# Reordering of independent steps on ScalarE and VectorE in the projection phase and the recurrence phase

A Trainium2 kernel in raw Bass, reviewed for correctness before it was run.

## The reference

~~~python
import jax, jax.numpy as jnp
from jax import lax
import numpy as np
D_MODEL = 1024
BATCH = 1
SEQ = 2048
DEPTH = 1
CHUNK = 64
NORM_EPS = 1e-6
L2_EPS = 1e-6
CONV_WIDTH = D_MODEL // 2
CONV_K = 3
HGRN_HEADS = 4
HGRN_DK = 128
HGRN_DV = 128
HGRN_WIDTH = HGRN_HEADS * HGRN_DK
GDN_QK_HEADS = 4
GDN_V_HEADS = 8
GDN_DK = 128
GDN_DV = 128
GDN_CONV_K = 4
GDN_QK_WIDTH = GDN_QK_HEADS * GDN_DK
GDN_V_WIDTH = GDN_V_HEADS * GDN_DV
N_BRANCHES = 3
IN_SPLITS = (CONV_WIDTH, CONV_WIDTH, CONV_WIDTH, CONV_WIDTH,
             HGRN_WIDTH, HGRN_WIDTH, HGRN_HEADS * HGRN_DV, HGRN_HEADS * HGRN_DV,
             GDN_QK_WIDTH, GDN_QK_WIDTH, GDN_V_WIDTH, GDN_V_HEADS, GDN_V_HEADS, GDN_V_WIDTH,
             N_BRANCHES * D_MODEL)
IN_COLS = sum(IN_SPLITS)
MIN_F = 1e-30
kernel_name = "hybrid_conv_hgrn2_gdn_gated_merge"
def rmsnorm(x, w):
    xf = x.astype(jnp.float32)
    y = xf * lax.rsqrt(jnp.mean(xf * xf, axis=-1, keepdims=True) + NORM_EPS)
    return (y * w.astype(jnp.float32)).astype(x.dtype)
def head_rmsnorm(o, w):
    return o * lax.rsqrt(jnp.mean(o * o, axis=-1, keepdims=True) + NORM_EPS) * w.astype(jnp.float32)
def l2norm(x):
    return x * lax.rsqrt(jnp.sum(x * x, axis=-1, keepdims=True) + L2_EPS)
def masked_exp(diff, mask):
    return jnp.where(mask, jnp.exp(jnp.where(mask, diff, 0.0)), 0.0)
def causal_dwconv(x, w):
    k = w.shape[0]
    return lax.conv_general_dilated(
        x, w[:, None, :].astype(x.dtype), window_strides=(1,), padding=((k - 1, 0),),
        dimension_numbers=('NWC', 'WIO', 'NWC'), feature_group_count=x.shape[-1])
def to_chunks(x, heads):
    b, s, hd = x.shape
    return x.reshape(b, s // CHUNK, CHUNK, heads, hd // heads).transpose(0, 3, 1, 2, 4)
def scalar_chunks(x):
    b, s, h = x.shape
    return x.reshape(b, s // CHUNK, CHUNK, h).transpose(0, 3, 1, 2)
def from_chunks(o):
    b, h, n, l, d = o.shape
    return o.transpose(0, 2, 3, 1, 4).reshape(b, n * l, h, d)
def hgrn2_chunked(q, k, v, log_f):
    g = jnp.cumsum(log_f, axis=-2)
    g_last = g[..., -1:, :]
    q_inter = q * jnp.exp(g)
    k_state = k * jnp.exp(g_last - g)
    causal = jnp.tril(jnp.ones((CHUNK, CHUNK), dtype=bool))[:, :, None]
    mv = lambda a: jnp.moveaxis(a, 2, 0)
    def step(state, inp):
        qc, kc, vc, gc, qi, ks, gl = inp
        diff = gc[..., :, None, :] - gc[..., None, :, :]
        decay = masked_exp(diff, causal)
        scores = jnp.einsum('bhtk,bhtsk,bhsk->bhts', qc, decay, kc)
        o = jnp.einsum('bhts,bhsv->bhtv', scores, vc) + jnp.einsum('bhtk,bhkv->bhtv', qi, state)
        state = jnp.exp(gl)[..., 0, :, None] * state + jnp.einsum('bhsk,bhsv->bhkv', ks, vc)
        return state, o
    b, h = q.shape[0], q.shape[1]
    s0 = jnp.zeros((b, h, q.shape[-1], v.shape[-1]), jnp.float32)
    _, o = lax.scan(step, s0, (mv(q), mv(k), mv(v), mv(g), mv(q_inter), mv(k_state), mv(g_last)))
    return jnp.moveaxis(o, 0, 2)
def gated_delta_chunked(q, k, v, log_a, beta):
    g = jnp.cumsum(log_a, axis=-1)
    g_last = g[..., -1]
    diff = g[..., :, None] - g[..., None, :]
    strict = jnp.tril(jnp.ones((CHUNK, CHUNK), dtype=bool), -1)
    causal = jnp.tril(jnp.ones((CHUNK, CHUNK), dtype=bool))
    decay_strict = masked_exp(diff, strict)
    decay_causal = masked_exp(diff, causal)
    kb = k * beta[..., None]
    m = jnp.einsum('bhntk,bhnsk->bhnts', k, kb) * decay_strict
    eye = jnp.eye(CHUNK, dtype=jnp.float32)
    rhs = jnp.concatenate([v, k * jnp.exp(g)[..., None]], axis=-1)
    sol = lax.linalg.triangular_solve(eye + m, rhs, left_side=True, lower=True, unit_diagonal=True)
    u, w = sol[..., :v.shape[-1]], sol[..., v.shape[-1]:]
    a_qk = jnp.einsum('bhntk,bhnsk->bhnts', q, kb) * decay_causal
    q_inter = q * jnp.exp(g)[..., None]
    k_state = kb * jnp.exp(g_last[..., None] - g)[..., None]
    mv = lambda a: jnp.moveaxis(a, 2, 0)
    def step(state, inp):
        uc, wc, aqk, qi, ks, gl = inp
        e = uc - jnp.einsum('bhlk,bhkv->bhlv', wc, state)
        o = jnp.einsum('bhlk,bhkv->bhlv', qi, state) + jnp.einsum('bhts,bhsv->bhtv', aqk, e)
        state = jnp.exp(gl)[..., None, None] * state + jnp.einsum('bhlk,bhlv->bhkv', ks, e)
        return state, o
    b, h = q.shape[0], q.shape[1]
    s0 = jnp.zeros((b, h, q.shape[-1], v.shape[-1]), jnp.float32)
    _, o = lax.scan(step, s0, (mv(u), mv(w), mv(a_qk), mv(q_inter), mv(k_state), mv(g_last)))
    return jnp.moveaxis(o, 0, 2)
def setup_inputs(seed: int = 0) -> dict:
    key = jax.random.key(seed)
    ks = jax.random.split(key, 16)
    f32 = jnp.float32
    nrm = lambda k, shape, scale: jax.random.normal(k, shape, f32) * scale
    dt = jnp.exp(jax.random.uniform(ks[7], (DEPTH, GDN_V_HEADS), f32, np.log(1e-3), np.log(1e-1)))
    return {
        "x": nrm(ks[0], (BATCH, SEQ, D_MODEL), 1.0),
        "norm_w": 1.0 + nrm(ks[1], (DEPTH, D_MODEL), 0.02),
        "w_in": nrm(ks[2], (DEPTH, D_MODEL, IN_COLS), D_MODEL ** -0.5),
        "b_gate": nrm(ks[3], (DEPTH, N_BRANCHES * D_MODEL), 0.1),
        "conv_a": nrm(ks[4], (DEPTH, CONV_K, CONV_WIDTH), CONV_K ** -0.5),
        "conv_c": nrm(ks[5], (DEPTH, GDN_CONV_K, 2 * GDN_QK_WIDTH + GDN_V_WIDTH), GDN_CONV_K ** -0.5),
        "a_log": jnp.log(jax.random.uniform(ks[6], (DEPTH, GDN_V_HEADS), f32, 1.0, 16.0)),
        "dt_bias": dt + jnp.log(-jnp.expm1(-dt)),
        "lower_bounds": nrm(ks[8], (DEPTH, HGRN_WIDTH), 0.5),
        "hgrn_norm_w": 1.0 + nrm(ks[9], (DEPTH, HGRN_DV), 0.02),
        "gdn_norm_w": 1.0 + nrm(ks[10], (DEPTH, GDN_DV), 0.02),
        "w_out_a": nrm(ks[11], (DEPTH, CONV_WIDTH, D_MODEL), CONV_WIDTH ** -0.5),
        "w_out_b": nrm(ks[12], (DEPTH, HGRN_HEADS * HGRN_DV, D_MODEL), (HGRN_HEADS * HGRN_DV) ** -0.5),
        "w_out_c": nrm(ks[13], (DEPTH, GDN_V_WIDTH, D_MODEL), GDN_V_WIDTH ** -0.5),
        "w_o": nrm(ks[14], (DEPTH, D_MODEL, D_MODEL), D_MODEL ** -0.5),
        "final_norm_w": 1.0 + nrm(ks[15], (D_MODEL,), 0.02),
    }
def reference(x, norm_w, w_in, b_gate, conv_a, conv_c, a_log, dt_bias, lower_bounds,
              hgrn_norm_w, gdn_norm_w, w_out_a, w_out_b, w_out_c, w_o, final_norm_w):
    f32 = jnp.float32
    bsz, seq = x.shape[0], x.shape[1]
    split_idx = tuple(int(s) for s in np.cumsum(IN_SPLITS)[:-1])
    p = jax.nn.softmax(lower_bounds.astype(f32), axis=0)
    lbs = jnp.cumsum(p, axis=0) - p[0]
    for l in range(DEPTH):
        h = rmsnorm(x, norm_w[l])
        proj = jnp.einsum('bsd,dc->bsc', h, w_in[l])
        (a_b, a_c, a_x, a_z, b_q, b_f, b_i, b_z,
         c_q, c_k, c_v, c_beta, c_a, c_z, g_all) = jnp.split(proj, split_idx, axis=-1)
        gates = jax.nn.sigmoid(g_all + b_gate[l]).reshape(bsz, seq, N_BRANCHES, D_MODEL)
        y_a = a_b * causal_dwconv(a_c * a_x, conv_a[l]) * jax.nn.silu(a_z)
        y_a = jnp.einsum('bsc,cd->bsd', y_a, w_out_a[l])
        lb = lbs[l].reshape(1, HGRN_HEADS, 1, 1, HGRN_DK)
        qb = to_chunks(jax.nn.silu(b_q.astype(f32)) * HGRN_DK ** -0.5, HGRN_HEADS)
        fz = to_chunks(b_f.astype(f32), HGRN_HEADS)
        f_gate = lb + (1.0 - lb) * jax.nn.sigmoid(fz)
        log_f = jnp.log(jnp.maximum(f_gate, MIN_F))
        kb = 1.0 - f_gate
        vb = to_chunks(b_i.astype(f32), HGRN_HEADS)
        o_b = from_chunks(hgrn2_chunked(qb, kb, vb, log_f))
        y_b = head_rmsnorm(o_b, hgrn_norm_w[l]).reshape(bsz, seq, -1) * jax.nn.silu(b_z.astype(f32))
        y_b = jnp.einsum('bsc,cd->bsd', y_b.astype(x.dtype), w_out_b[l])
        qkv = jax.nn.silu(causal_dwconv(jnp.concatenate([c_q, c_k, c_v], axis=-1), conv_c[l])).astype(f32)
        qc, kc, vc = jnp.split(qkv, (GDN_QK_WIDTH, 2 * GDN_QK_WIDTH), axis=-1)
        rep = GDN_V_HEADS // GDN_QK_HEADS
        qc = jnp.repeat(l2norm(qc.reshape(bsz, seq, GDN_QK_HEADS, GDN_DK)), rep, axis=2) * GDN_DK ** -0.5
        kc = jnp.repeat(l2norm(kc.reshape(bsz, seq, GDN_QK_HEADS, GDN_DK)), rep, axis=2)
        beta = jax.nn.sigmoid(c_beta.astype(f32))
        log_a = -jnp.exp(a_log[l].astype(f32)) * jax.nn.softplus(c_a.astype(f32) + dt_bias[l].astype(f32))
        o_c = gated_delta_chunked(
            to_chunks(qc.reshape(bsz, seq, -1), GDN_V_HEADS), to_chunks(kc.reshape(bsz, seq, -1), GDN_V_HEADS),
            to_chunks(vc, GDN_V_HEADS), scalar_chunks(log_a), scalar_chunks(beta))
        y_c = head_rmsnorm(from_chunks(o_c), gdn_norm_w[l]).reshape(bsz, seq, -1) * jax.nn.silu(c_z.astype(f32))
        y_c = jnp.einsum('bsc,cd->bsd', y_c.astype(x.dtype), w_out_c[l])
        merged = gates[:, :, 0] * y_a + gates[:, :, 1] * y_b + gates[:, :, 2] * y_c
        x = x + jnp.einsum('bsd,de->bse', merged, w_o[l])
    return rmsnorm(x, final_norm_w)
_drawn_inputs = setup_inputs
def setup_inputs(seed=0):
    import zlib
    import numpy as np
    out = dict(_drawn_inputs(seed))
    spreads = {}
    factors = {'norm_w': 3.089,
     'b_gate': 3.016,
     'hgrn_norm_w': 8.0,
     'gdn_norm_w': 8.0,
     'final_norm_w': 2.861}
    for name, (base, spread) in spreads.items():
        noise = np.random.default_rng([zlib.crc32(name.encode()), seed]).standard_normal(out[name].shape)
        drawn = base * np.exp(spread * noise) if base else spread * noise
        out[name] = __import__('jax').numpy.asarray(drawn.astype(out[name].dtype))
    for name, factor in factors.items():
        out[name] = (out[name] * factor).astype(out[name].dtype)
    return out
~~~

## The kernel before

This version passed the check below.

Parts that the change does not touch are left out, as marked.

~~~python
from contextlib import ExitStack
import concourse.bass as bass
from concourse import mybir
F32 = mybir.dt.float32
F32R = mybir.dt.float32r
I32 = mybir.dt.int32
ALU = mybir.AluOpType
ACT = mybir.ActivationFunctionType
P = 128
LEVELS = P.bit_length() - 1
BLK = 512
EPS = 1e-6
MIN_F = 1e-30
F_SPLIT = 2.0 ** -60
NEG_HALF = -0.5
TABLES = "natural_log_exp_and_others"
SILU_TABLES = "silu_and_others"
SIGMOID_TABLES = "sigmoid_and_others"
class Dims:
    def __init__(self, x, w_in, w_out_a, w_out_b, w_out_c):
        self.seq, self.d = x.shape[1], x.shape[2]
        self.cols = w_in.shape[2]
# ... lines 23 to 107 left out
class Constants:
    def __init__(self, nc, dm, io, keep, c):
        self.nc, self.dm, self.io, self.keep, self.rows = nc, dm, io, keep, vector_rows(dm)
        self.vec = c.enter_context(nc.sbuf_tensor("vec", [P, P], F32))
        self.low = c.enter_context(nc.sbuf_tensor("low", [P, 4, dm.hh], F32))
        sem = lambda n: c.enter_context(nc.semaphore("c_" + n))
# ... lines 114 to 168 left out
def norm_and_transpose(nc, dm, io, keep, h_dram, front):
    rows = vector_rows(dm)
    K, V = dm.kt, dm.vh
    HK, T = K // 2, dm.win
    first = 2 * BLK // P
    per = BLK // P
    XIN, XN, HT, SETS = 4, 3, 2, 3
    bh, bl = front["h_high"], front["h_low"]
    assert T == 2 * first
    with ExitStack() as c:
        sb = lambda n, s, d=F32: c.enter_context(nc.sbuf_tensor(n, s, d))
# ... lines 180 to 188 left out
        ps = [c.enter_context(nc.psum_tensor(f"ps_h{i}", [P, BLK], F32)) for i in range(2 * SETS)]
        ps_s = [c.enter_context(nc.psum_tensor(f"ps_s{i}", [P, BLK], F32)) for i in range(2)]
        sem = lambda n: c.enter_context(nc.semaphore("n_" + n))
# ... lines 192 to 396 left out
BASE = 4
SUB = 1 << BASE
# ... lines 399 to 402 left out
def project(nc, dm, io, keep, front, h_dram, s_dram, y_dram, g_dram):
# ... lines 404 to 406 left out
    SB, HK = dm.seq // (2 * BLK), K // 2
# ... lines 408 to 421 left out
    N = len(pairs)
    assert N % SB == 0
    last_of = [sb * (N // SB) + N // SB - 1 for sb in range(SB)]
    kind = [x[2] for x in pairs]
    def before(p):
        return p - 1 if p > 0 and p - 1 not in last_of else None
    product_no, form_no = {}, {}
    for p in range(N):
        q = before(p)
        for of, j in ((p, P1), (q, P4), (p, P2), (q, P3), (p, P6), (p, P5), (p, P7)):
            if of is not None:
                product_no[of, j] = len(product_no) + 1
        if p in last_of:
            for j in (P4, P3):
                product_no[p, j] = len(product_no) + 1
# ... lines 437 to 446 left out
    RING = 4
# ... lines 448 to 462 left out
    with ExitStack() as c:
        sb_ = lambda n, s, d=F32: c.enter_context(nc.sbuf_tensor(n, s, d))
# ... lines 465 to 476 left out
        T, V = dm.win, dm.vh
        z = free_ap(t3[:], 0, [[T * V, 6], [1, T * V]])
        bank = lambda n: c.enter_context(nc.psum_tensor(n, [P, BLK], F32))
        X, Y, Z = ([bank(f"p_{n}{i}") for i in range(2)] for n in "xyz")
        E = [c.enter_context(nc.psum_tensor(f"p_e{i}", [P, 4, P], F32)) for i in range(2)]
# ... lines 482 to 486 left out
        def sem(n):
            own_sems.append(nc.alloc_semaphore("p_" + n))
# ... lines 489 to 522 left out
        dve_lows = (P1, (P7, 0), P2, P6, P5, (P7, 1), P4, P3)
        assert all((p - 1) % 2 == 0 and kind[p] == kind[p - 1] == "gate" for p in last_of)
        def halves(j):
            return (j[0], slice(HK // 2 * j[1], HK // 2 * (j[1] + 1))) if isinstance(j, tuple) else (j, slice(0, HK))
# ... lines 527 to 552 left out
        with nc.Block() as block:
            @block.sync
            def _(sp):
# ... lines 556 to 562 left out
                def load_block(sb, n):
                    if n in b_free:
                        sp.wait_ge(prod, product_no[last_of[sb - 1], b_free[n]])
                    else:
                        sp.wait_ge(posted, len([p for p in posted_of if p <= last_of[sb - 1]]))
                    k, t = b_block[n]
                    sp.dma_start(b_place[n], h_dram[HK * k:HK * k + HK, :, (2 * sb + t) * BLK:(2 * sb + t + 1) * BLK].rearrange("k p n -> p k n")
# ... lines 570 to 587 left out
                def first_keys():
                    sp.wait_ge(posted, posted_of.index(begin - 1) + 1)
                    for r in range(RING):
                        sp.wait_ge(out_done[r], 16 * len([n for n in range(len(results)) if n % RING == r and results[n][0] <= last_of[0]]))
                    sp.dma_start(qk.rearrange("p a (b n) -> p (a b) n", n=P), s_dram[tiles["q"]:tiles["q"] + 2 * dm.qh, :, 0:P].rearrange("t p n -> p t n")
                                 ).then_inc(keys_in, 16)
# ... lines 594 to 620 left out
                for p in range(N):
                    q = before(p)
                    own = [x for x in results if x[0] == q]
                    first = 2 if q is not None and kind[q] == "forget" else 0
                    if p in last_of and p + 1 < N:
                        sb, late = pairs[p][0] + 1, [x for x in results if x[0] == p]
                        for x in own[:2]:
# ... lines 628 to 658 left out
                    for x in own[first:]:
                        store(x)
                    if p + 3 in last_of and p + 4 < N:
                        load_block(pairs[p][0] + 1, "b11")
                    if p == begin + 2:
# ... lines 664 to 694 left out
            def _(pe):
                def product(p, j, to, opens):
                    pe.wait_ge(low, form_no[p, j])
                    if p - 1 in last_of:
                        sb = pairs[p][0]
                        if sb > 0:
# ... lines 701 to 731 left out
                for p in range(N):
# ... lines 733 to 751 left out
                    product(p, P7, X[p % 2], False)
                    if p in last_of:
                        c21(p)
                        c12_last(p)
            @block.scalar
            def _(act):
# ... lines 758 to 766 left out
                def token_high(sb, j):
                    of, _ = halves(j)
                    exact, high_, _ = split_parts(j)
                    act.wait_ge(prod, product_no[last_of[sb - 1], of])
                    if of in of_block:
                        act.wait_ge(b_in[of_block[of]], 16 * sb)
# ... lines 773 to 825 left out
                def finish_mid(q):
# ... lines 827 to 829 left out
                    elif kind[q] == "forget":
                        logs_of(q, 0)
                def finish_late(q):
                    if kind[q] == "conv":
                        silu_conv((q, 1, 1))
# ... lines 835 to 851 left out
                def first_norms():
                    nc.scalar.preload_act_table_set(TABLES)
                    for g in range(2):
                        rn = t3[:, g, :]
                        act.wait_ge(sq_sum, g + 1)
                        fn(rn, E[g][:].rearrange("p a n -> p (a n)"), ACT.Ln, bias=keep["eps"][:, 0:1]).then_inc(rn_made, 1)
                        act.wait_ge(rn_made, 2 * g + 1)
                        fn(rn, rn, ACT.Exp, scale=NEG_HALF).then_inc(rn_made, 1)
                    nc.scalar.preload_act_table_set(SIGMOID_TABLES)
                def first_decays_between():
                    nc.scalar.preload_act_table_set(TABLES)
                    act.wait_ge(qk_made, 2)
                    for g in range(2):
                        act.wait_ge(gb_sum, g + 1)
                        fn(four(dec0, g), E[g][:], ACT.Exp).then_inc(dec_made, 1)
                    nc.scalar.preload_act_table_set(SIGMOID_TABLES)
                def first_blocks():
                    act.wait_ge(x_set, 1)
                    act.wait_ge(aq_made, 2)
                    fn(inverse, begun["X"][:], ACT.Copy).then_inc(x_banked, 1)
                def first_inverses():
                    act.wait_ge(x_step, x_steps)
                    fn(begun["XI"][:], inverse, ACT.Copy).then_inc(xi_made, 1)
                    fn(begun["XT"][:], free_ap(inverse, 0, [[1, SUB], [SUB, SUB]]), ACT.Copy).then_inc(xi_made, 1)
                def third_copy(p):
                    act.wait_ge(prod, product_no[p, P7])
                    if p > 0:
                        act.wait_ge(c22, p)
                    fn(u3[:], X[p % 2][:], ACT.Copy).then_inc(u3_ready, 1)
                opening = {begin + 3: first_squares, begin + 4: first_norms, begin + 6: first_decays_between,
                           N - 1: first_blocks}
                act.sem_inc(high, 1)
                for j in (P2, P6, P5, P7):
                    high_part(0, j)
                act.wait_ge(tail_v, 3)
                fn(z[:, 1, :], z[:, 0, :], ACT.Exp, scale=-1.0).then_inc(tail_a, 1)
                fn(z[:, 4, :], z[:, 3, :], ACT.Exp).then_inc(tail_a, 1)
                fn(keep["a_log"][:], keep["a_log"][:], ACT.Exp).then_inc(tail_a, 1)
                act.wait_ge(tail_a, 2)
                fn(z[:, 5, :], z[:, 4, :], ACT.Ln, bias=1.0).then_inc(tail_a, 1)
                nc.scalar.preload_act_table_set(SILU_TABLES)
                for p in range(N):
                    q, more = before(p), p + 1 < N
                    act.wait_ge(prod, product_no[p, P1])
                    if p > 0:
                        act.wait_ge(c11, p)
                    fn(m1[:], X[p % 2][:], ACT.Copy).then_inc(m1_ready, 1)
                    if more:
                        high_part(p + 1, P1)
                    if p - 1 in last_of:
                        finish_late(p - 1)
                        finish_last(p - 1)
                    if p in last_of and more:
                        token_high(pairs[p][0] + 1, P1)
                    if q is not None:
                        finish_early(q)
                        if q in x_by_act:
                            from_x(q)
                    high_part(p, P4)
                    if more:
                        high_part(p + 1, P2)
                    high_part(p, P3)
                    after_switch = p - 2 in last_of
                    if q is not None and not after_switch:
                        finish_mid(q)
                    if p in opening:
                        opening[p]()
                    act.wait_ge(prod, product_no[p, P6])
                    if p >= 2:
                        act.wait_ge(c12, p - 1)
                    fn(u2[:, p % 2, :], X[p % 2][:], ACT.Copy).then_inc(u2_ready, 1)
                    if p - 1 in last_of:
                        token_high(pairs[p][0], P4)
                        third_copy(p)
                        token_high(pairs[p][0], P3)
                    if more:
                        high_part(p + 1, P6)
                    if q is not None and not after_switch:
                        finish_late(q)
                    if more:
                        high_part(p + 1, P5)
                    if p - 1 in last_of:
                        nc.scalar.preload_act_table_set(SILU_TABLES)
                    else:
                        third_copy(p)
                    if after_switch:
                        finish_mid(q)
                        finish_late(q)
                    if not more:
                        first_inverses()
                    if p in last_of and more:
                        for j in (P5, (P7, 0), P2, P6):
                            token_high(pairs[p][0] + 1, j)
                    if more:
                        high_part(p + 1, P7)
                    if q is not None:
                        finish_last(q)
                    if p in last_of:
                        if more:
                            token_high(pairs[p][0] + 1, (P7, 1))
                        finish_early(p)
                        if p in x_by_act:
                            from_x(p)
                        finish_mid(p)
                        if not more:
                            finish_late(p)
                            finish_last(p)
            @block.vector
            def _(dve):
                tt, ts, stt = nc.vector.tensor_tensor, nc.vector.tensor_scalar, nc.vector.scalar_tensor_tensor
                chain = [0]
                def link(ins):
                    chain[0] += 1
                    ins.then_inc(step, 1)
                    dve.wait_ge(step, chain[0])
                def token_sum(sb, j):
                    at, of_low = len(sum_order) * (sb - 1), lambda l: len(dve_lows) * (sb - 1) + dve_lows.index(l) + 1
                    of, k = halves(j)
                    if of == P5:
                        dve.wait_ge(b_in["b12"], 16 * sb)
                        dve.wait_ge(b_low_dve, of_low(P1))
                        x = tt(work[:], b_place["b12"], work[:], ALU.subtract)
                    elif of == P7:
                        if k.start == 0:
                            dve.wait_ge(b_in["b22"], 16 * sb)
                        else:
                            dve.wait_ge(b_low_dve, of_low((P7, 0)))
                        x = tt(t3[:], b_place["b22"][:, k, :], b_place["b12"][:, k, :], ALU.subtract)
                    elif of == P6:
                        dve.wait_ge(b_sum, at + sum_order.index(P5) + 1)
                        p = last_of[sb - 1] - 1
                        for x in results:
                            if x[0] == p:
                                dve.wait_ge(by_act, act_no[x])
                        x = tt(t2, wide(b_place["b22"]), wide(work[:]), ALU.subtract)
                    else:
                        dve.wait_ge(b_sum, at + sum_order.index(P6) + 1)
                        dve.wait_ge(b_in["b21_again"], 16 * sb)
                        dve.wait_ge(b_low_dve, of_low(P5))
                        x = tt(form_place[P4], wide(b_place["b21_again"]), t2, ALU.subtract)
# ... lines 992 to 1121 left out
                def finish_mid(q):
# ... lines 1123 to 1126 left out
                    elif kind[q] == "gated":
                        gate_of(q, 0)
                def finish_late(q):
                    if kind[q] == "conv":
                        conv(q, 1, 1)
# ... lines 1132 to 1202 left out
                for p in range(N):
# ... lines 1204 to 1208 left out
                    if more:
                        zeroth_sum(p + 1)
                    if p - 1 in last_of:
                        token_low(pairs[p][0], P4)
                    if more:
# ... lines 1214 to 1221 left out
                    if p in opening:
                        opening[p]()
                    half_ends, sb = p in last_of and more, pairs[p][0] + 1
                    if half_ends:
                        token_low(sb, P1)
                    if p - 1 in last_of:
                        token_low(pairs[p][0], P3)
                    if q is not None:
# ... lines 1230 to 1235 left out
                    if not more:
                        first_substitution()
                    if p - 2 in last_of:
                        take_c22(p)
                    if q is not None:
                        finish_late(q)
                    if p - 2 not in last_of:
                        take_c22(p)
                    if p in last_of:
                        if q is not None:
                            finish_last(q)
# ... lines 1247 to 1255 left out
                        take_c12(p)
                        finish_late(p)
                        finish_last(p)
                        if half_ends:
# ... lines 1260 to 1264 left out
def recur(nc, dm, io, keep, front, lead, s_dram, y_dram):
    tiles, H, Q, V = branch_tiles(dm), dm.hh, dm.qh, dm.vh
    assert H == 4 and Q == 4 and V == 8
    NH, NK, NZ = 5 * H, 2 * Q, 2 * V
    KH, QH, NG, VH, ZH = (tiles[k] for k in ("hk", "hq", "h_neg_g", "hv", "hz"))
    HOP = H * P
    last = P - 1
    win = dm.win
    NB = P // SUB
    hw, begun = keep["head_w"], front["begun"]
    ak_dram, inv_dram = begun["ak_dram"], begun["inv_dram"]
    with ExitStack() as c:
        sb = lambda n, s, d=F32: c.enter_context(nc.sbuf_tensor(n, s, d))
# ... lines 1278 to 1280 left out
        W = sb("W", [P, V, P])
# ... lines 1282 to 1290 left out
        R, TT = sb("R", [P, V, P]), sb("T", [P, V, P])
# ... lines 1292 to 1299 left out
        bank = lambda n: c.enter_context(nc.psum_tensor("b_" + n, [P, 4, P], F32))
        G, HB, M = [bank(f"g{i}") for i in range(2)], [bank(f"h{i}") for i in range(2)], [bank(f"m{i}") for i in range(4)]
        sems, per = {}, {}
        def count(**each):
            for n, k in each.items():
                sems[n], per[n] = c.enter_context(nc.semaphore("r_" + n)), k
# ... lines 1306 to 1314 left out
        k_in, ak_out, x_in, x_out, xt_out, r_in, t_in = (c.enter_context(nc.semaphore("r_" + n)) for n in (
            "k_in", "ak_out", "x_in", "x_out", "xt_out", "r_in", "t_in"))
        h_in, z_in = ([c.enter_context(nc.semaphore(f"r_{n}{u}")) for u in range(2)] for n in ("h_in", "z_in"))
        yh_out, yc_out = lead["y_out"]
        lead_done, zeroed, split, m_col, col_exp, cols, pairs_set = (c.enter_context(nc.semaphore("r_" + n)) for n in (
# ... lines 1320 to 1328 left out
        XP = lambda v: free_ap(M[0][0:V * NB, 0, :], 0, [[SUB, SUB], [1, SUB]])
# ... lines 1330 to 1333 left out
        with nc.Block() as block:
# ... lines 1335 to 1739 left out
            def _(act):
# ... lines 1741 to 1757 left out
                def decays_from_start(v):
                    wait(act, v - 1, "qg_ready", 1)
                    for g in range(2):
                        wait(act, v, "m_ga", g + 1)
                        fn(four(eg, g), M[2 + g][:], ACT.Exp).then_inc(sems["eg_ready"], 1)
                def level_exp(w, l):
                    wait(act, w, "dx_ready", l + 1)
                    more = w + 1 < win
# ... lines 1766 to 1828 left out
                def rstd_h(w):
                    wait(act, w, "m_hn", 1)
                    fn(HB[1][:], HB[1][:], ACT.Ln, scale=mean, bias=eps).then_inc(sems["rnh_ready"], 1)
                    wait(act, w, "rnh_ready", 1)
                    fn(HB[1][:], HB[1][:], ACT.Exp, scale=NEG_HALF).then_inc(sems["rnh_ready"], 1)
                begun_before(act, "sq_ready", "rn_ready", "dec_ready", "eg_ready", "x_banked", "x_ready", "xt_ready")
                act.wait_ge(k_in, 16)
                fn(sq[:].rearrange("p a (b n) -> p (a b) n", n=P), kin, ACT.Square).then_inc(sems["sq_ready"], 1)
                act.wait_ge(m_col, 1)
                fn(col[:].rearrange("p i w c -> p (i w c)"), HB[1][:, 0:3, :].rearrange("p i n -> p (i n)"), ACT.Exp).then_inc(col_exp, 1)
                level_exp(0, 0)
                for w in range(win):
                    v = w + 1
                    copy_v(w)
                    if w > 0:
                        rstd_h(w - 1)
                    copy_w(w, 4)
                    if w == 0:
                        key_norms(1)
                    copy_k(w)
                    if 0 < w < win - 1:
                        decays_between(v)
                    copy_hv(w)
                    level_exp(w, 1)
                    if w == 0:
                        decays_between(v)
                        copy_w(w, 5)
                    from_start_h(w)
                    if v < win:
                        decays_from_start(v)
                    level_exp(w, 2)
                    if w > 0:
                        copy_w(w, 5)
                    level_exp(w, 3)
                    level_exp(w, 4)
                    copy_w(w, 6)
                    if v < win:
                        blocks_in(v)
                    level_exp(w, 5)
                    level_exp(w, 6)
                    if v < win:
                        level_exp(w, 7)
                    copy_e(w)
                    square_c(w, 0)
                    if v < win:
                        inverses_out(v)
                    square_c(w, 1)
                    if v < win:
                        copy_hk(w)
                    rstd_c(w, 0)
                    square_h(w)
                    rstd_c(w, 1)
                    if v + 1 < win:
                        key_norms(v + 1)
                    if v < win:
                        level_exp(v, 0)
                rstd_h(win - 1)
            @block.vector
            def _(dve):
                tt, ts, stt, pred = nc.vector.tensor_tensor, nc.vector.tensor_scalar, nc.vector.scalar_tensor_tensor, nc.vector.copy_predicated
                def over(mask, l, n):
                    return free_ap(mask[:, l, :], 0, [[0, n], [1, P]]).bitcast(I32)
                def keys(v):
                    if v > 0:
                        wait(dve, v - 1, "m_ks", 2)
                        wait(dve, v - 1, "m_kt", 1)
                        wait(dve, v - 1, "qg_ready", 1)
                    if v > 0:
                        dve.wait_ge(k_in, 16 * v)
                    for g in range(2):
                        wait(dve, v, "rn_ready", 2 * g + 2)
                        tt(qkn[:, g, :].rearrange("p (h n) -> p h n", n=P), kin[:, Q * g:Q * g + Q, :],
                           rn[:, g, :].rearrange("p (h n) -> p h n", n=P), ALU.mult).then_inc(sems["qkn_ready"], 1)
                def product(g, part):
                    return free_ap(M[g][:, part, :], 0, [[2 * P, 2], [0, 2], [1, P]])
                two = lambda t, g: four(t, g).rearrange("p (a b) n -> p a b n", b=2)
                def an_keys(v):
                    wait(dve, v, "dm_ready", 1)
                    wait(dve, v - 2, "m_w", 2 * levels)
                    if v >= 2:
                        dve.wait_ge(ak_out, 16 * (v - 1))
                    for g in range(2):
                        wait(dve, v, "m_kq", g + 1)
                        tt(two(ak(v), g), product(g, 1), two(dec, g), ALU.mult).then_inc(sems["ak_ready"], 1)
                def an_queries(v):
                    wait(dve, v - 2, "m_o", 2)
                    for g in range(2):
                        tt(two(aq(v), g), product(g, 0), two(dec, g), ALU.mult).then_inc(sems["aq_ready"], 1)
                def unit_diagonal(v):
                    dve.wait_ge(x_in, 16 * (v + 1))
                    nc.vector.memset(free_ap(X[:], 0, [[SUB + 1, SUB]]), 1.0).then_inc(sems["x_set"], 1)
                def substitute(v, rows):
                    for j in rows:
                        at = 2 * (SUB - 2 - j)
                        if at == 0:
                            wait(dve, v, "x_banked", 1)
                        else:
                            wait(dve, v, "x_step", at)
                        n = SUB - 1 - j
                        above = free_ap(XP(v), j + 1, [[SUB, j], [1, n]])
                        tt(part[:, 0:j, 0:n], free_ap(X[:], j, [[SUB, j], [0, n]]), free_ap(XP(v), j * SUB + j + 1, [[0, j], [1, n]]),
                           ALU.mult).then_inc(sems["x_step"], 1)
                        wait(dve, v, "x_step", at + 1)
                        tt(above, above, part[:, 0:j, 0:n], ALU.add).then_inc(sems["x_step"], 1)
                def residual(w):
                    wait(dve, w, "vt_ready", 2)
                    for h in range(V):
                        if h % 4 == 0:
# ... lines 1937 to 1946 left out
                def pair_scores(w):
                    wait(dve, w - 1, "m_ho", 1)
                    wait(dve, w, "m_hs", 1)
                    tt(A[:], HB[0][:], free_ap(pairs, 0, [[0, H], [1, P]]), ALU.mult).then_inc(sems["h_pred"], 1)
                def level_kq(w, l):
                    b = 1 << l
                    wait(dve, w, "h_exp", l + 1)
# ... lines 1954 to 1996 left out
                        for k in (2 * u, 2 * u + 1):
                            dve.wait_ge(front["out_done"][k], front["out_total"][k])
                    if w >= 2:
                        dve.wait_ge(yc_out[u], 16 * (w // 2))
                    for g in range(2):
                        wait(dve, w, "sqc_ready", g + 1)
                        stt(yc[:, u, 4 * g:4 * g + 4, :], M[2 + g][:], hw[:, 1:2], zin[:, u, V + 4 * g:V + 4 * g + 4, :], ALU.mult,
                            ALU.mult).then_inc(sems["t1c_ready"], 1)
                def weigh_h(w):
                    u = w % 2
                    if w >= 2:
                        dve.wait_ge(yh_out[u], 16 * (w // 2))
                    wait(dve, w, "sqh_ready", 1)
                    stt(yh[:, u, :, :], HB[0][:], hw[:, 0:1], hin[:, u, ZH:ZH + H, :], ALU.mult, ALU.mult).then_inc(sems["t1h_ready"], 1)
                def result_c(w, g):
                    wait(dve, w, "t1c_ready", g + 1)
                    wait(dve, w, "rnc_ready", 2 * g + 2)
                    y = yc[:, w % 2, 4 * g:4 * g + 4, :]
                    tt(y, y, G[g][:], ALU.mult).then_inc(sems["y_c"], 1)
                def result_h(w):
                    wait(dve, w, "t1h_ready", 1)
                    wait(dve, w, "rnh_ready", 2)
                    tt(yh[:, w % 2, :, :], yh[:, w % 2, :, :], HB[1][:], ALU.mult).then_inc(sems["y_h"], 1)
                def state_c(w):
                    for n, h in enumerate((4, 5, 6, 7, 0, 1, 2, 3)):
                        if n % 4 == 0:
                            wait(dve, w, "m_ds", n // 4 + 1)
                        stt(S[:, h, :], S[:, h, :], col[:, 2, w, h:h + 1], M[h // 4][:, h % 4, :], ALU.mult, ALU.add).then_inc(sems["s_done"], 1)
                def state_h(w):
                    wait(dve, w, "m_hds", 1)
                    for h in range(H):
                        stt(SH[:, h, :], SH[:, h, :], egh[:, h, last:P], HB[1][:, h, :], ALU.mult, ALU.add).then_inc(sems["hs_done"], 1)
                ts(la_parts[:, 0, :, :], ab[:, :, 0:V], 1.0, None, ALU.mult).then_inc(split, 1)
                dve.wait_ge(split, 1)
                tt(la_parts[:, 1, :, :], ab[:, :, 0:V], la_parts[:, 0, :, :].bitcast(F32), ALU.subtract).then_inc(split, 1)
                ts(ones_r[:], keep["ones"][:], 1.0, None, ALU.mult).then_inc(zeroed, 1)
                tt(later_r[:], keep["ones"][:], masks["causal"][:], ALU.subtract).then_inc(zeroed, 1)
                ts(neg_b[:], ab[:, :, V:2 * V], -1.0, None, ALU.mult).then_inc(split, 1)
                begun_before(dve, "qkn_ready", "ak_ready", "aq_ready", "x_set", "x_step", "res")
                pair_kq(0)
                for w in range(win):
                    v = w + 1
                    more = v < win
                    if w > 0:
                        pair_kq(w)
                        residual(w)
                    if 0 < w < win - 1:
                        keys(v)
                    if w > 0:
                        result_h(w - 1)
                    level_32(w)
                    if w == 0:
                        keys(v)
                        dve.wait_ge(split, 3)
                        dve.wait_ge(col_exp, 1)
                        ts(col[:, 0, :, :], col[:, 0, :, :], -1.0, None, ALU.mult).then_inc(cols, 1)
                        tt(col[:, 1, :, :], col[:, 1, :, :], neg_b[:], ALU.mult).then_inc(cols, 1)
                        dve.wait_ge(cols, 2)
                        dve.wait_ge(pairs_set, 1)
                    elif more:
                        an_keys(v)
                    level_kq(w, 1)
                    pair_scores(w)
                    if w == 0:
                        an_keys(v)
                    if more:
                        an_queries(v)
                    level_kq(w, 2)
                    level_pred(w, 1)
                    level_64(w)
                    level_kq(w, 3)
                    level_pred(w, 2)
                    if w == 0:
                        nc.vector.memset(S[:], 0.0).then_inc(zeroed, 1)
                        nc.vector.memset(SH[:], 0.0).then_inc(zeroed, 1)
                        dve.wait_ge(zeroed, 4)
                    if more:
                        unit_diagonal(v)
                    level_kq(w, 4)
                    if more:
                        substitute(v, (14, 13, 12))
                    level_pred(w, 3)
                    level_128(w)
                    level_kq(w, 5)
                    level_pred(w, 4)
                    if more:
                        substitute(v, (11, 10, 9))
                    level_kq(w, 6)
                    level_pred(w, 5)
                    if more:
                        substitute(v, (8, 7, 6, 5))
                    level_pred(w, 6)
                    if more:
                        substitute(v, (4, 3, 2, 1))
                    weigh_c(w)
                    if more:
                        state_c(w)
                    weigh_h(w)
                    result_c(w, 0)
                    if more:
                        state_h(w)
                    result_c(w, 1)
                result_h(win - 1)
def merge(nc, dm, io, keep, front, lead, y_dram, g_dram, out):
    D, T, R = dm.d // P, dm.blk, BLK // P
    NY = dm.wa + dm.hh + dm.vh
    assert dm.wa == dm.hh == 4 and dm.vh == 8 and dm.kt == D == 8 and dm.d == 2 * BLK
    UNITS, SLOTS = 4 * D * T, 3
    with ExitStack() as c:
        sb = lambda n, s, d=F32: c.enter_context(nc.sbuf_tensor("m_" + n, s, d))
        yh, yl_c = sb("yh", [P, NY, BLK], F32R), sb("yl", [P, dm.vh, BLK], F32R)
        oh, ol = sb("oh", [P, D, dm.d], F32R), sb("ol", [P, D, dm.d], F32R)
        mh, ml = sb("mh", [P, D, BLK], F32R), sb("ml", [P, D, BLK], F32R)
        wraw_last = sb("wo_raw", [P, 4, P])
        wh, wl = sb("wo_high", [P, SLOTS, 4, P], F32R), sb("wo_low", [P, SLOTS, 4, P], F32R)
        gt = front["ring"][:, 0:3, :]
        tmp = front["raw1"][:, 0, :, :].rearrange("p (a b) n -> p a (b n)", a=2)
        xr = front["rows"]
        fw = front["raw1"][:, 1, :, :].rearrange("p b n -> p (b n)")
        st = sb("st", [P, 2, 3])
        Q = [c.enter_context(nc.psum_tensor(f"b_o{i}", [P, 2, BLK], F32)) for i in range(4)]
        sem = lambda n: c.enter_context(nc.semaphore("m_" + n))
        w_in, g_in = [sem(f"w_in{s}") for s in range(SLOTS)], [sem(f"g_in{b}") for b in range(3)]
        y_in, o_in = [sem(f"y_in{k}") for k in range(4)], [sem(f"o_in{k}") for k in range(2)]
        x_in, x_out, fw_in = [sem(f"x_in{s}") for s in range(2)], [sem(f"x_out{s}") for s in range(2)], sem("fw_in")
        w_high, w_low, y_high, y_low, o_high, o_low = (sem(n) for n in ("w_high", "w_low", "y_high", "y_low", "o_high", "o_low"))
        unit_done, row_done = sem("unit_done"), sem("row_done")
        gated, summed, m_high, m_low = sem("gated"), sem("summed"), sem("m_high"), sem("m_low")
        added, stat, out_ready = sem("added"), sem("stat"), sem("out_ready")
        raw = lambda t: t.bitcast(F32)
        yh_out, yc_out = lead["y_out"]
        yl = lambda a, b: lead["yl"][:, a:b, :] if a < 8 else yl_c[:, a - 8:b - 8, :]
        wraw = lambda u: lead["wraw"][:, u % SLOTS, :, :] if u % SLOTS < 2 else wraw_last[:]
        of_ab = lambda n, b: Q[2 * (n % 2)][:, b, :]
        of_c = lambda n: Q[1][:, n % 2, :]
        of_row = (3, 0, 3, 2)
        of_o = ((), (0,), (1,), (2, 3), (4,), (5,), (6, 7), ())
        of_w = (io["w_out_a"][0], io["w_out_b"][0], io["w_out_c"][0, 0:4 * P, :], io["w_out_c"][0, 4 * P:8 * P, :])
        with nc.Block() as block:
            @block.sync
            def _(sp):
                def load_y(tb, k):
                    if tb > 0:
                        sp.wait_ge(unit_done, 4 * (D * tb - 1) + k + 1)
                    sp.dma_start(raw(yl(4 * k, 4 * k + 4)), y_dram[4 * k:4 * k + 4, :, tb * BLK:(tb + 1) * BLK].rearrange("k p n -> p k n")
                                 ).then_inc(y_in[k], 16)
                def load_w(u):
                    if u >= SLOTS:
                        sp.wait_ge(w_low, u - SLOTS + 1)
                    d = u // 4 % D
                    sp.dma_start(wraw(u), of_w[u % 4][:, d * P:(d + 1) * P].rearrange("(k p) c -> p k c", p=P)
# ... lines 2148 to 2403 left out
def hybrid_trunk(nc, io, out):
    dm = Dims(io["x"], io["w_in"], io["w_out_a"], io["w_out_b"], io["w_out_c"])
    h_dram = nc.dram_tensor("h_scratch", [dm.kt, P, dm.seq], F32).ap()
    s_dram = nc.dram_tensor("branch_scratch", [branch_tiles(dm)["end"], P, dm.seq], F32).ap()
    y_dram = nc.dram_tensor("y_scratch", [dm.wa + dm.hh + dm.vh, P, dm.seq], F32).ap()
    g_dram = nc.dram_tensor("gate_scratch", [3 * dm.kt, P, dm.seq], F32).ap()
    with ExitStack() as c:
        sb = lambda n, s, d=F32: c.enter_context(nc.sbuf_tensor(n, s, d))
# ... lines 2412 to 2418 left out
        out_done = [c.enter_context(nc.semaphore(f"p_out_done{r}")) for r in range(4)]
        late = c.enter_context(ExitStack())
        lb = lambda n, s: late.enter_context(nc.sbuf_tensor(n, s, F32, side="right"))
# ... lines 2422 to 2424 left out
        with ExitStack() as f:
            fb = lambda n, s, d: f.enter_context(nc.sbuf_tensor(n, s, d))
            base = -(-nc.sbuf_base // 32) * 32
            heads = lambda t: t.rearrange("p a (b n) -> p (a b) n", n=P)
            begun = {"qk": work[:, 0:2, :], "spare": heads(work[:, 2:4, :]), "dec": heads(t3[:]), "later": fresh[:, 0:P], "pairs": fresh[:, P:2 * P],
# ... lines 2430 to 2433 left out
                     "ak_dram": nc.dram_tensor("an_scratch", [dm.vh * (P * P + P)], F32).ap(),
                     "inv_dram": [nc.dram_tensor(f"inverse_scratch{i}", [dm.vh * (P * P + P)], F32).ap() for i in range(2)]}
# ... lines 2436 to 2444 left out
        y_out = [[c.enter_context(nc.semaphore(f"r_{n}_out{u}")) for u in range(2)] for n in ("yh", "yc")]
# ... lines 2446 to 2449 left out
_INS = ["x", "norm_w", "w_in", "b_gate", "conv_a", "conv_c", "a_log", "dt_bias", "lower_bounds",
        "hgrn_norm_w", "gdn_norm_w", "w_out_a", "w_out_b", "w_out_c", "w_o", "final_norm_w"]
def kernel(**inputs):
# ... lines 2453 to 2458 left out
    for name in _INS:
        a = _np.ascontiguousarray(inputs[name])
        arrays[f"in_{name}_dram"] = a
        io[name] = nc.dram_tensor(f"in_{name}_dram", a.shape, _mybir.dt.from_np(a.dtype), kind="ExternalInput").ap()
    out = nc.dram_tensor("out_0_dram", inputs["x"].shape, _mybir.dt.float32, kind="ExternalOutput").ap()
# ... lines 2464 to 2467 left out
~~~

## The change

The change shortens stalls by moving steps within the ScalarE and VectorE instruction streams without altering the arithmetic. In the projection, ScalarE's late finishing step for the first pair after the token-block switch moves into the following trip, so operand splitting no longer waits behind a VectorE convolution. In the recurrence, the next window's first level exponential runs ahead of the key norms. VectorE takes the first window's level-1 and level-2 products ahead of the key work, and takes the first gated-delta result before weighing the HGRN output.

~~~diff
--- before.py
+++ after.py
@@ -900,8 +900,10 @@
                         high_part(p + 1, P1)
                     if p - 1 in last_of:
                         finish_late(p - 1)
                         finish_last(p - 1)
+                    if p - 3 in last_of:
+                        finish_late(p - 2)
                     if p in last_of and more:
                         token_high(pairs[p][0] + 1, P1)
                     if q is not None:
                         finish_early(q)
@@ -935,9 +937,8 @@
                     else:
                         third_copy(p)
                     if after_switch:
                         finish_mid(q)
-                        finish_late(q)
                     if not more:
                         first_inverses()
                     if p in last_of and more:
                         for j in (P5, (P7, 0), P2, P6):
@@ -1877,12 +1878,12 @@
                         copy_hk(w)
                     rstd_c(w, 0)
                     square_h(w)
                     rstd_c(w, 1)
+                    if v < win:
+                        level_exp(v, 0)
                     if v + 1 < win:
                         key_norms(v + 1)
-                    if v < win:
-                        level_exp(v, 0)
                 rstd_h(win - 1)
             @block.vector
             def _(dve):
                 tt, ts, stt, pred = nc.vector.tensor_tensor, nc.vector.tensor_scalar, nc.vector.scalar_tensor_tensor, nc.vector.copy_predicated
@@ -2045,24 +2046,28 @@
                     if w > 0:
                         result_h(w - 1)
                     level_32(w)
                     if w == 0:
+                        level_kq(w, 1)
                         keys(v)
                         dve.wait_ge(split, 3)
                         dve.wait_ge(col_exp, 1)
                         ts(col[:, 0, :, :], col[:, 0, :, :], -1.0, None, ALU.mult).then_inc(cols, 1)
                         tt(col[:, 1, :, :], col[:, 1, :, :], neg_b[:], ALU.mult).then_inc(cols, 1)
                         dve.wait_ge(cols, 2)
                         dve.wait_ge(pairs_set, 1)
-                    elif more:
-                        an_keys(v)
-                    level_kq(w, 1)
+                    else:
+                        if more:
+                            an_keys(v)
+                        level_kq(w, 1)
                     pair_scores(w)
                     if w == 0:
+                        level_kq(w, 2)
                         an_keys(v)
                     if more:
                         an_queries(v)
-                    level_kq(w, 2)
+                    if w > 0:
+                        level_kq(w, 2)
                     level_pred(w, 1)
                     level_64(w)
                     level_kq(w, 3)
                     level_pred(w, 2)
@@ -2090,10 +2095,10 @@
                         substitute(v, (4, 3, 2, 1))
                     weigh_c(w)
                     if more:
                         state_c(w)
+                    result_c(w, 0)
                     weigh_h(w)
-                    result_c(w, 0)
                     if more:
                         state_h(w)
                     result_c(w, 1)
                 result_h(win - 1)
~~~

## The check

The check is the build for the chip, then a run in the instruction-level simulator with its race detector on. The run must end, and the outputs must be finite and agree with the reference within bounds. The ways it can end:

A. it passes
B. a data race: two accesses to the same memory (SBUF, PSUM or DRAM) that nothing orders, a PSUM bank conflict among them
C. a semaphore race: a wait that different increments can meet, or an increment or clear that is not ordered with a wait and can change what the wait sees
D. deadlock or hang: instructions wait on each other for ever, whether the build finds the cycle, the simulator stops, or the run times out
E. NaN or inf turns up in an output or on the way
F. wrong values: finite, but they differ from the reference by more than the check allows
G. a read of memory that was never written or still holds another tile's data, or an access out of bounds
H. the build refuses the kernel: no space, an operand or instruction that the hardware rules do not allow, or a check of the builder such as low-precision accumulation
I. the chip stops the program with an error

## The review, before the run

Only program order on ScalarE and VectorE moves. No operand, shape or dtype changes. The risks are wait cycles, cumulative counts whose order shifts, and orderings that were only transitive.

**Projection, ScalarE.**
- The old code ran `finish_late(q)` at `after_switch`, where `p - 2 in last_of` and `q = p - 1`. The new guard `p - 3 in last_of` with `finish_late(p - 2)` names the same pair one trip later, so it runs exactly once.
- `last_of` ends at N-1, so the guard fires only for interior switches. At small p, `p - 3` is negative and not in the list.
- The call still precedes `finish_early(q)` of the next pair. `by_act` order holds unless `finish_last` of that pair increments it. The visible conv case ends with `silu_conv((q, 1, 1))` in the late step, so that is unlikely.
- SP's `for x in own[first:]: store(x)` for this pair now waits until ScalarE passes `high_part(p + 1, P1)` of the next trip. A cycle would need those weights to be loaded after the store. The last pair of a block already finishes late in the next trip, behind the same `high_part`, so a sufficient load lead is plausible.
- No table reload is visible between the old and new places, so the SILU set should remain active.

**Recurrence, `level_exp(v, 0)` before `key_norms(v + 1)`.**
- The exponential waits on `dx_ready` of window v. The key norms belong to window v+1 and feed `keys(v + 1)`, which runs a trip later. No visible path runs from those norms to `dx_ready`.
- `h_exp` order is unchanged. At w = win-2 there are no further key norms, and at win-1 neither call runs.

**Recurrence, `result_c(w, 0)` before `weigh_h(w)`.**
- `result_c` waits `t1c_ready` and `rnc_ready`. ScalarE issues `rstd_c(w, 0)` before `square_h(w)`, so the new order follows ScalarE's.
- `weigh_h` still waits `sqh_ready` before reading `HB[0]`. The two steps write different tiles and increment different semaphores.

**Recurrence, VectorE at w == 0: least trusted.**
- `level_kq(0, 1)` waits for `h_exp` 2. ScalarE reaches `level_exp(0, 1)` only after `copy_v`, `copy_w(0, 4)`, `key_norms(1)`, `copy_k(0)` and `copy_hv(0)`.
- VectorE now issues `keys(1)` and both `cols` increments after that wait. If `copy_k(0)` scaled by `col[:, 1]` behind `cols`, or if TensorE queued the window-1 products (on `qkn_ready`) before the hv transposes, the engines would block for ever. Those bodies are not shown.
- `key_norms(1)` needs `sq_ready` and a TensorE sum, not `keys(1)`. `level_32(0)` still comes first, so its consumers are unaffected.
- `level_kq(0, 2)` waits for `h_exp` 3, behind `decays_between(1)`, `copy_w(0, 5)` and `decays_from_start(1)`. The last reads `M[2 + g]`, while `an_keys(1)` and `an_queries(1)` read `M[0]` and `M[1]`. `keys(1)` now precedes that wait, so window-1 products can proceed.
- `dve.wait_ge(col_exp, 1)` no longer precedes `level_kq(0, 1)`. The `HB[1]` read by the column exponential is still earlier in ScalarE's FIFO than `level_exp(0, 1)`, so a later TensorE write to `HB[1]` remains ordered through `h_exp`.
- `pairs_set` is still awaited before `pair_scores`, its visible user.
- For w > 0 the emitted sequence is the old one: `an_keys` if more, level 1, scores, queries, level 2. Each level is emitted once, so counts per window match.

Numerics and initialisation are unchanged. The moved steps go through helpers with their own waits, and no visible line closes a cycle.

Chances: A 0.62, B 0.08, C 0.02, D 0.22, E 0.01, F 0.03, G 0.01, H 0.01, I 0.00.

Forecast: A

## The result

The version failed with a data race.

~~~text
RaceCondition: Single-core race (core 0)
READ(ring) without proper synchronization with prior op WRITE(ring) which is Activation instruction #668, but this READ is only synchronized with Activation instructions through #665. The current op is SDMA packets on HWDGE queue of SP (qSPDynamicHW) engines 0,1,2,3,4,5,6,7,8,9,10,11,12,13,14,15 (#274 on engine 0).
Prior Instruction I-12402 : ACT Activation wait:S[p_conved]>=35 out=[dt.float32@ring_set+1024:[[2048, 128], [1, 512]]] in=[dt.float32@ring_set+1024:[[2048, 128], [1, 512]], 0, 1, 0] func=ActivationFunctionType.Silu  update:S[p_by_act]++1
Current Instruction I-1203 :  SP DMACopy wait:S[p_by_act]>=119 out=[dt.float32@branch_scratch_set+6292992:[[2048, 128], [1, 512]]] in=[dt.float32@ring_set+1024:[[2048, 128], [1, 512]]] queue=qSPDynamicHW mode=Copy oob_is_err=True cce_op=AluOpType.bypass single_packet=False ant_dge_precooked=True  update:S[p_out_done2]+=16
~~~

## The repair

A later version passed the same check. Against the failing version:

~~~diff
--- before.py
+++ after.py
@@ -897,18 +897,19 @@
                         act.wait_ge(c11, p)
                     fn(m1[:], X[p % 2][:], ACT.Copy).then_inc(m1_ready, 1)
                     if more:
                         high_part(p + 1, P1)
                     if p - 1 in last_of:
                         finish_late(p - 1)
                         finish_last(p - 1)
                     if p - 3 in last_of:
                         finish_late(p - 2)
+                        finish_last(p - 2)
                     if p in last_of and more:
                         token_high(pairs[p][0] + 1, P1)
                     if q is not None:
                         finish_early(q)
                         if q in x_by_act:
                             from_x(q)
                     high_part(p, P4)
                     if more:
                         high_part(p + 1, P2)
@@ -939,19 +940,19 @@
                     if after_switch:
                         finish_mid(q)
                     if not more:
                         first_inverses()
                     if p in last_of and more:
                         for j in (P5, (P7, 0), P2, P6):
                             token_high(pairs[p][0] + 1, j)
                     if more:
                         high_part(p + 1, P7)
-                    if q is not None:
+                    if q is not None and not after_switch:
                         finish_last(q)
                     if p in last_of:
                         if more:
                             token_high(pairs[p][0] + 1, (P7, 1))
                         finish_early(p)
                         if p in x_by_act:
                             from_x(p)
                         finish_mid(p)
                         if not more:
~~~

## Which parts matter

Each of these was run through the same check:

- only the part of the repair at lines 906 to 906 (from `if p in last_of and more:`) of the failing version: failed with a data race, as before
- only the part of the repair at lines 948 to 948 (from `if q is not None:`) of the failing version: failed with a data race, as before

## Why

The fault is an inverted order between two steps of the same pair on ScalarE. Take a trip p with `p - 2 in last_of`, so `after_switch` is true and `q` is p - 1.

The old code ran `finish_mid(q)`, `finish_late(q)` and later, still in trip p, `if q is not None:` / `finish_last(q)`. The change removed `finish_late(q)` from that trip. It put `finish_late(p - 2)` under `if p - 3 in last_of:` in the next trip. The call `finish_last(q)` stayed where it was. So for the first pair after each interior switch, the order became mid, last, late. Every other pair keeps late before last.

That matters because `by_act` is one cumulative semaphore and each result that ScalarE makes has a fixed number in it. The line `dve.wait_ge(by_act, act_no[x])` shows this scheme, and the tool shows the store using the same semaphore: `wait:S[p_by_act]>=119`.

The late writer in the message is an in-place Silu that ends with `update:S[p_by_act]++1`. It works at `ring_set+1024`, which is slot 2 of 512 columns and agrees with `p_out_done2`. If the late result holds number 119 and `finish_last` increments `by_act` first, that increment becomes the 119th and the Silu's own becomes a later one. SP's wait passes on the wrong increment and the DMA reads the slot with nothing ordering it after the Silu.

The tool says the same: the writer is #668 and the read is synchronised only through #665. The gap fits the visible order if `high_part` emits one activation. #665 would be the last activation of `finish_last`, #666 the next trip's `m1` copy, #667 that trip's `high_part(p + 1, P1)`, and #668 the deferred `silu_conv((q, 1, 1))`. This count is an inference, since the body of `high_part` is left out.

The repair defers the pair's last step too. `finish_last(p - 2)` now follows `finish_late(p - 2)`, and the guard `if q is not None and not after_switch:` removes the early call. Increments again come in late, last order, so the wait is met by the writer's own increment. This cures the ordering and does not merely silence the checker.

The runs of parts show that both lines are needed. With only the added call, the early `finish_last(q)` still runs ahead of the late step, and the step runs twice. With only the guard, that pair's `finish_last` is never issued. Both failed with a data race.

The reordered steps of the recurrence, on ScalarE and on VectorE, have nothing to do with the failure. The repair leaves all of them in place and the check passes.

The evidence does not settle what `finish_last` does for this pair, how many increments it makes, or the number of the trip that failed, since N is not shown. It also does not show the operands of the race when only the guard is applied; a missing writer is plausible, but its message is not shown.

## On a chip

It could do harm on a chip: the store could send the slot's contents from before the Silu to `branch_scratch`, giving finite wrong values with no error. This rests on the code and the tool message, and on the Trainium skill's page on DMA bandwidth and descriptors, by which a semaphore wait holds only the issuing sequencer, so nothing delays the transfer once the count is met. How often the store would win the race is not shown.

## The review in hindsight

The step that went wrong is: "`by_act` order holds unless `finish_last` of that pair increments it. The visible conv case ends with `silu_conv((q, 1, 1))` in the late step, so that is unlikely." It named the exact condition for the failure and then set it aside. That the late step ends with a Silu says nothing about what `finish_last` increments.

The other half of the check was right but covered only one neighbour: "The call still precedes `finish_early(q)` of the next pair." The step that it left out was the same pair's `finish_last`, which the change left in the earlier trip. The unchanged lines `if q is not None:` / `finish_last(q)` stand visibly after `finish_mid(q)` in the loop, so the inversion for q = p - 1 could be read before any run. All the other places that call both issue late before last.

The body of `finish_last` is left out, so its increments could not be confirmed. An inverted order on a cumulative semaphore with fixed `act_no` numbers still deserved to be the least trusted place and more than 0.08 for B. The review spent that place on `w == 0` in the recurrence, which the repaired version keeps unchanged. Its finding that the late call runs exactly once was right, but it did not bear on the order.

## What to carry to other kernels

When a step that increments a cumulative semaphore moves to a later trip, list every other step that increments the same semaphore between the old place and the new one. If waits use fixed numbers per result, one such step left behind takes the moved step's number and releases a reader early. Check the sibling steps of the same item as well as those of the next item. Counting that each call still runs once does not show that the order still matches the numbering.
